# A change to a kernel

A Trainium2 kernel in raw Bass. Each change is traced through the code before it is run; then its result is given, and at the end why.

## The inputs

From the reference program:

~~~python
D_MODEL = 1024
BATCH = 1
SEQ = 256
DEPTH = 2
CHUNK = 64
N_A = DEPTH // 2
N_B = DEPTH - N_A
N_DENSE = (DEPTH + 1) // 2
N_MOE = DEPTH // 2
GMLP_CHUNK = 128
A_FFN = 6 * D_MODEL
A_HALF = A_FFN // 2
A_GROUPS = 8
A_GROUP_DIM = A_HALF // A_GROUPS
B_HEAD_DIM = 64
B_HEADS = D_MODEL // B_HEAD_DIM
Q_BLOCK = 128
D_FF = ((8 * D_MODEL // 3 + 255) // 256) * 256
N_EXPERTS = 8
TOP_K = 2
D_EXPERT = 7 * D_MODEL // 2
RMS_EPS = 1e-6
NEG_INF = -1e30
HEAD_DIM = 64
ROT_DIM = HEAD_DIM // 4
ROPE_THETA = 500000.0
DIL_GROUPS = ((128, 1), (512, 4), (2048, 16))
HEADS_PER_DIL_GROUP = 2
N_HEADS_A = len(DIL_GROUPS) * HEADS_PER_DIL_GROUP
N_HEADS_B = 6
N_HEADS_M = 4
MOBA_BLOCK = 256
MOBA_TOPK = 3
MOBA_Q_CHUNK = 32
N_MEM = 256
D_FF_2 = 4 * D_MODEL
N_BRANCH = 3
WIDTH_A = N_HEADS_A * HEAD_DIM
WIDTH_A_OUT = HEADS_PER_DIL_GROUP * HEAD_DIM
WIDTH_B = N_HEADS_B * HEAD_DIM
WIDTH_M = N_HEADS_M * HEAD_DIM
D_IN = 3 * WIDTH_A + 3 * WIDTH_B + WIDTH_M + N_BRANCH * D_MODEL
def setup_inputs(seed=0):
    out = dict(first_inputs(seed))
    for name, value in second_inputs(seed + 1).items():
        if name != "x":
            out[name + "_2"] = value
    return out
def setup_inputs(seed=0):
    import zlib
    import numpy as np
    out = dict(_drawn_inputs(seed))
    spreads = {}
    factors = {'a_v_norm_g': 3.173,
     'kv_norm_g': 8.0,
     'kv_b_f': 3.658,
     'k_norm_g': 3.925,
     'b_norm_g': 4.478,
     'q_norm_g': 8.0,
     'norm_mix_2': 3.945,
     'norm_mem_2': 8.0}
    for name, (base, spread) in spreads.items():
        noise = np.random.default_rng([zlib.crc32(name.encode()), seed]).standard_normal(out[name].shape)
        drawn = base * np.exp(spread * noise) if base else spread * noise
        out[name] = jnp.asarray(drawn.astype(out[name].dtype))
    for name, factor in factors.items():
        out[name] = (out[name] * factor).astype(out[name].dtype)
    return out
~~~

## The kernel

This version passes the check below. Parts that the changes do not touch are left out, as marked.

~~~python
from contextlib import ExitStack
import concourse.bass as bass
from concourse import mybir
F32 = mybir.dt.float32
F32R = mybir.dt.float32r
BF16 = mybir.dt.bfloat16
I32 = mybir.dt.int32
U32 = mybir.dt.uint32
ALU = mybir.AluOpType
ACT = mybir.ActivationFunctionType
AX = mybir.AxisListType
P = 128
S = 256
NT = S // P
D = 1024
KC = D // P
BANK = 512
EPS = 1e-6
DEPTH = 2
# ... lines 20 to 23 left out
NA = A_HALF // BANK
D_FF = 2816
NF = D_FF // 256
HEADS = D // HD
N_EXP = 8
D_EXP = 3584
NS = D_EXP // BANK
SLOTS = P
# ... lines 32 to 40 left out
UNIT = 2048
# ... lines 42 to 44 left out
C_ID, C_TRI, C_IOTA, C_ONES, C_COS = 0, 128, 256, 384, 640
# ... lines 46 to 49 left out
G_M = 40
G_K, G_Q, G_BF, G_L = 48, 49, 50, 51
N_SML = G_L + DEPTH * 3 * KC
# ... lines 53 to 101 left out
    last = [None, None]
# ... lines 103 to 114 left out
H_NUM = {k: n for n, k in enumerate(H_FIRST + H_LAYER)}
N_HL = len(H_LAYER)
PROJ = {k: n for n, k in enumerate([("av", c) for c in range(NA)] + QKVG + [("in", c) for c in range(NQ)] + [("mk", 0)]
                                   + [("in", NQ + c) for c in GATES])}
N_PL = NQ + NG + 1
HID = {k: n for n, k in enumerate([("au", c) for c in range(NA)] + [("fu", c) for c in range(NF)]
# ... lines 121 to 127 stand in the diff
    keys = []
    for g in range(N_STEP):
        keys += [("up", g, j) for j in range(4)]
        if g >= 1:
            keys += [("dn", g - 1, i) for i in range(2)]
# ... lines 133 to 135 left out
EU = {k: n for n, k in enumerate(EXPERT)}
# ... lines 137 to 165 left out
        out.append((t, m))
    return out
ITEMS1, ITEMS2 = items_first(), items_layer()
BESIDE1 = [[0], [1], [2], [3], [4, 6], [5], [7]]
# ... lines 170 to 176 stand in the diff
        def sb(name, shape, dt=F32):
            return ctx.enter_context(nc.sbuf_tensor(name, shape, dt))
        def sem(name):
            return ctx.enter_context(nc.semaphore(name))
# ... lines 181 to 184 left out
        xr = sb("xr", [P, NT, D])
        x_hi = sb("x_hi", [P, KC, S], F32R)
        x_lo = sb("x_lo", [P, KC, S], F32R)
        t_hi = sb("t_hi", [P, KC, S], F32R)
        t_lo = sb("t_lo", [P, KC, S], F32R)
        gu = sb("gu", [P, NT, BANK])
        pr = sb("pr", [P, NT, BANK])
# ... lines 192 to 195 left out
        sml = sb("sml", [P, N_SML])
# ... lines 197 to 203 left out
        sd = sb("sd", [P, 2 * HEADS])
# ... lines 205 to 210 left out
        npass_i = sb("npass_i", [P, 1], I32)
        ident = cst[:, C_ID:C_ID + P]
        tri = cst[:, C_TRI:C_TRI + P]
        iota = cst[:, C_IOTA:C_IOTA + P]
# ... lines 215 to 218 left out
        def slab(n, width=NT * D, at=0):
            return arena[:, n * NT * D + at:n * NT * D + at + width]
        v_a = slab(0, NT * A_HALF).rearrange("p (t n) -> p t n", t=NT)
        gv_b = slab(3, A_HALF)
        wsT = slab(4, A_GROUPS * P, at=D).rearrange("p (g i) -> p g i", g=A_GROUPS)
        ws = slab(5, A_GROUPS * P).rearrange("p (g j) -> p g j", g=A_GROUPS)
        wsr = slab(5).rearrange("p (t g i) -> p t g i", t=NT, g=A_GROUPS)
        k_t = slab(0).rearrange("p (t n) -> p t n", t=NT)
        v_t = slab(1).rearrange("p (t n) -> p t n", t=NT)
        q_t = slab(2).rearrange("p (t n) -> p t n", t=NT)
        gate_t = slab(3).rearrange("p (t n) -> p t n", t=NT)
        sq_t = slab(4).rearrange("p (t n) -> p t n", t=NT)
        sel = slab(5).rearrange("p (h j) -> p h j", h=HEADS)
        fz = sq_t[:, 0, 0:S]
        fa = sq_t[:, 0, S:2 * S]
# ... lines 234 to 240 stand in the diff
        ye = slab(1, D)
        lg = slab(1, NT * 8, at=D).rearrange("p (t n) -> p t n", t=NT)
        mx8 = slab(1, NT * 8, at=D + 16).rearrange("p (t n) -> p t n", t=NT)
        mi8 = slab(1, NT * 8, at=D + 32).bitcast(U32).rearrange("p (t n) -> p t n", t=NT)
        mif = slab(1, NT * 8, at=D + 48).rearrange("p (t n) -> p t n", t=NT)
        gw = slab(1, NT * 4, at=D + 64).rearrange("p (t n) -> p t n", t=NT)
        one1 = slab(1, NT * 8, at=D + 80).rearrange("p (t n) -> p t n", t=NT)
        chosen = slab(1, NT * 8, at=D + 96).rearrange("p (t n) -> p t n", t=NT)
        gate1 = slab(1, NT * 8, at=D + 112).rearrange("p (t n) -> p t n", t=NT)
        gate2 = slab(1, NT * 8, at=D + 128).rearrange("p (t n) -> p t n", t=NT)
        gates = slab(1, NT * 16, at=D + 144).rearrange("p (t n) -> p t n", t=NT)
        place = slab(1, NT * 16, at=D + 176).rearrange("p (t n) -> p t n", t=NT)
        most = slab(1, 2, at=D + 208)
# ... lines 254 to 258 left out
        gfin = slab(0, D)
        Y = ctx.enter_context(nc.psum_tensor("Y", [P, 4, BANK], F32))
        U = ctx.enter_context(nc.psum_tensor("U", [P, 2, BANK], F32))
# ... lines 262 to 268 left out
        side = [Y[:, NT + t, :] for t in range(NT)]
        def branch_banks(br):
            return {0: [Y[:, 0, :], Y[:, 1, :]], 2: [U[:, 0, :], U[:, 1, :]], 1: [Y[:, 2, :], Y[:, 3, :]]}[br]
        def tokens(e):
            return slice(e % 2 * SLOTS, (e % 2 + 1) * SLOTS)
# ... lines 274 to 277 left out
        s_const = sem("s_const")
        s_x = sem("s_x")
        s_mask = sem("s_mask")
        s_wsp = sem("s_wsp")
# ... lines 282 to 288 stand in the diff
        s_bf = sem("s_bf")
        loaded = [sem(f"loaded{i}") for i in range(RING)]
        hi_ready = sem("hi_ready")
        lo_ready = sem("lo_ready")
        unit_used = sem("unit_used")
# ... lines 294 to 299 left out
        y_tile = sem("y_tile")
        xr_ready = sem("xr_ready")
# ... lines 302 to 307 left out
        h_done = sem("h_done")
        v_step = sem("v_step")
# ... lines 310 to 330 left out
        r_diff = sem("r_diff")
        r_exp = sem("r_exp")
        r_chosen = sem("r_chosen")
        r_place = sem("r_place")
        r_done = sem("r_done")
        e_loaded = [sem(f"e_loaded{i}") for i in range(E_RAW)]
        e_hi = sem("e_hi")
# ... lines 338 to 343 stand in the diff
        e_turn = sem("e_turn")
        e_comb = sem("e_comb")
        e_silu = sem("e_silu")
        e_hid = sem("e_hid")
# ... lines 348 to 353 left out
        e_pass = sem("e_pass")
        s_out = sem("s_out")
        block = ctx.enter_context(nc.Block())
        def used(key, l=None):
            n = UNITS[key] + 1
            return n if l is None else l * N_LAYER + n
        def filled(key, l=None):
            n = T_NUM[key] + 1
            return n if l is None else l * N_TL + n
        def split(key, l=None):
            n = H_NUM[key] + 1
            return n if l is None else l * N_HL + n
        def proj(key, l=None):
            n = PROJ[key] + 1
            return n if l is None else l * N_PL + n
        def hid(key, l=None):
            n = HID[key] + 1
            return n if l is None else l * NU + n
        def norm_no(key, l=None):
            n = NORMS[key] + 1
            return n if l is None else l * 3 + n
        def xr_no(key, l=None):
            n = XRS[key] + 1
            return n if l is None else l * 2 + n
        def rs_no(key, l=None):
            n = LATE[key] + 1
            return n if l is None else l * 3 + n
        def h_no(stage, t, l=None):
            n = H_STAGE[stage] * NT + t + 1
            return n if l is None else l * (2 * NT) + n
# ... lines 384 to 388 left out
        def late(key, t):
            return rsn[:, LATE[key], t:t + 1]
        def sums_no(key, l=None):
            n = ["ad", "fd", "bo", "wo", "md"].index(key) + 1
            return n if l is None else l * 2 + n
# ... lines 394 to 407 left out
        def _(sp):
            sp.dma_start(h[:, :, :], x.rearrange("b (t p) d -> p (b t) d", p=P)).then_inc(s_x, 16)
            sp.dma_start(cst[:, :], cst_d).then_inc(s_const, 16)
            sp.dma_start(sml[:, :], sml_d).then_inc(s_const, 16)
            for u in range(N_FIRST):
                if u >= RING:
                    sp.wait_ge(lo_ready, u + 1 - RING)
                sp.dma_start(raw[:, unit_slot(u), :], w_first[u]).then_inc(loaded[unit_slot(u)], 16)
            sp.wait_ge(xr_ready, xr_no("O"))
            sp.sem_inc(e_lo, E_RAW)
            npass = sp.alloc_register("npass")
            with sp.Fori(0, npass) as ps:
                base = sp.snap(ps * N_EU)
                for k in range(N_EU):
                    if k == E_RAW - RING:
                        sp.wait_ge(lo_ready, N_FIRST)
                    sp.wait_ge(e_lo, base + (k + 1))
                    sp.dma_start(e_raw(k), w_expert[k]).then_inc(e_loaded[k % E_RAW], 16)
                sp.wait_ge(r_done, 1)
                sp.reg_load(npass, npass_i[0:1, 0:1])
            passes = sp.value_load(npass_i[0:1, 0:1], min_val=1, max_val=2)
            units = sp.snap(passes * N_EU + E_RAW)
            sp.wait_ge(e_lo, units)
            for l in range(DEPTH):
                for u in range(N_FIRST, N_FIRST + N_LAYER):
                    if u == N_FIRST + RING:
                        sp.wait_ge(h_done, h_no("X", 1, l))
                        sp.dma_start(memr, mem.rearrange("b (t p) d -> p (b t) d", p=P)).then_inc(s_mem, 16)
# ... lines 436 to 442 stand in the diff
        def _(pool):
            pool.dma_start(mask_f, masks_d).then_inc(s_mask, 16)
            pool.dma_start(ws, a_w_spatial[0].rearrange("g i j -> i g j")).then_inc(s_wsp, 16)
            pool.dma_start(gv_b, gv_d.partition_broadcast(P)).then_inc(s_gv, 16)
# ... lines 447 to 454 stand in the diff
        def _(act):
            at = [0]
            def hi(u, l=None):
                s = unit_slot(u)
                n = LANDED[u]
                act.wait_ge(loaded[s], n if l is None else l * (N_LAYER // RING * 16) + n)
                if u >= RING:
                    n = u + 1 - RING
                    act.wait_ge(unit_used, n if l is None else l * N_LAYER + n)
                act.activation(w_hi[:, s, :], raw[:, s, :], ACT.Copy).then_inc(hi_ready, 1)
            def ahead(key, l=None):
                end = N_FIRST if l is None else N_FIRST + N_LAYER
                while at[0] < min(UNITS[key] + AHEAD + 1, end):
                    hi(at[0], l)
                    at[0] += 1
            def root(key, n, l=None):
                act.wait_ge(n_var, norm_no(key, l))
                act.activation(sd[:, 0:n], var[:, 0:n], ACT.Sqrt).then_inc(n_sd, 1)
                if key in LATE:
                    act.wait_ge(rs_ready, rs_no(key, l))
            def split_rows(name, dest, gain, l=None, groups=4, start=0):
                for g in range(start, groups):
                    act.wait_ge(t_filled, filled((name, g), l))
                    b = T_BANK[name, g]
                    t, k0, tok = token_tile(g)
                    if gain is None:
                        last = act.activation(dest[:, k0:k0 + 4, tok], T[:, b, :].rearrange("p (k n) -> p k n", k=4), ACT.Copy)
                    else:
                        for i in range(4):
                            last = act.activation(dest[:, k0 + i, tok], T[:, b, i * P:(i + 1) * P], ACT.Copy,
                                                  scale=gain[:, k0 + i:k0 + i + 1])
                    last.then_inc(t_split, 1)
            def split_moved(name, dest, gain, before, last, after, l=None):
                ahead(before, l)
                split_rows(name, dest, gain, l, groups=2)
                ahead(last, l)
                ahead(after, l)
                split_rows(name, dest, gain, l, start=2)
            def gains(c):
                return sml[:, c:c + KC]
            def evac(key, dest, func, banks, norm, l=None):
                ahead((*key, 1), l)
                act.wait_ge(unit_used, used((*key, 1), l))
# ... lines 498 to 500 left out
            def hidden(key, func, norm, l=None, width=BANK):
# ... lines 502 to 505 left out
                act.wait_ge(unit_used, used((*key, 1), l))
# ... lines 507 to 523 left out
            def split_hidden(key, chunks, l=None):
                buf = key[1] % 2
                for b in range(chunks // 2):
# ... lines 527 to 529 left out
                    act.activation(d.rearrange("p k n -> p (k n)"), T[:, T_BANK[k], :], ACT.Copy).then_inc(t_split, 1)
            def split_o0(dest, chunks, l=None):
                act.wait_ge(o0_turned, 1 if l is None else l + 2)
                for g in range(2):
                    k = slice(4 * g, min(4 * g + 4, chunks))
                    n = k.stop - k.start
                    act.activation(dest[:, k, 0:P], Y[:, g, 0:n * P].rearrange("p (k n) -> p k n", k=n),
                                   ACT.Copy).then_inc(o0_hi, 1)
# ... lines 538 to 556 left out
            def pT_copy(i, l):
                act.wait_ge(p_turned, item_no(i, l))
                act.activation(pT_sb[:, 0:BANK], U[:, 0, :], ACT.Copy).then_inc(pT_a, 1)
# ... lines 560 to 569 left out
            def spatial():
                for j in range(1, NT * A_GROUPS, 2):
                    t, g = j // A_GROUPS, j % A_GROUPS
                    act.wait_ge(t_filled, filled(("sp", j)))
                    act.activation(v_a[:, t, g * A_GD:(g + 1) * A_GD], T[:, T_BANK["sp", j], 0:A_GD], ACT.Identity,
                                   bias=sml[:, G_BT + g:G_BT + g + 1]).then_inc(sp_a, 1)
# ... lines 576 to 603 left out
            def beside1(i):
                if i in (-1, 3):
                    evac_part(QKVG[{-1: 5, 3: 6}[i]], side)
                if i == 4:
                    act.wait_ge(bi_tile0, 1)
                    act.activation(gate_t[:, 0, BANK:2 * BANK], side[0], ACT.Sigmoid,
                                   scale=late("KV", 0)).then_inc(gate_tile0, 1)
                if AHEAD1[i + 1]:
                    ahead(AHEAD1[i + 1])
            softmax(ITEMS1, beside1)
            ahead(("bi", 3, 1))
# ... lines 615 to 630 stand in the diff
                last.then_inc(e_y, 1)
            npass = act.alloc_register("npass")
            with act.Fori(0, npass) as ps:
                gath0 = act.snap(ps * (2 * N_EXP))
                base = act.snap(ps * N_EU)
# ... lines 636 to 638 left out
                def e_hi_next():
# ... lines 640 to 643 left out
                    act.activation(w_hi[:, s, :], e_raw(k), ACT.Copy).then_inc(e_hi, 1)
# ... lines 645 to 654 left out
                for g in range(N_STEP):
# ... lines 656 to 664 left out
                    act.activation(gu[:, 0, :], U[:, 0, :], ACT.Silu).then_inc(e_silu, 1)
# ... lines 666 to 668 left out
                    act.activation(t_hi[:, 4 * (g % 2):4 * (g % 2) + 4, 0:SLOTS],
                                   T[:, g % 2, :].rearrange("p (k n) -> p k n", k=4), ACT.Copy).then_inc(e_thi, 1)
# ... lines 671 to 673 left out
                act.wait_ge(r_done, 1)
# ... lines 675 to 678 left out
            for l in range(DEPTH):
# ... lines 680 to 713 left out
                act.activation(t_hi[:, 0:4, P:S], T[:, 0, :].rearrange("p (k n) -> p k n", k=4), ACT.Copy).then_inc(t_split, 1)
                act.wait_ge(t_filled, filled(("oT2", 3), l))
                act.activation(t_hi[:, 4:6, P:S], T[:, 1, 0:S].rearrange("p (k n) -> p k n", k=2), ACT.Copy).then_inc(t_split, 1)
# ... lines 717 to 725 left out
            for t in range(NT):
                act.wait_ge(n_var, norm_no("X") + DEPTH * 3 + t)
                act.activation(sd[:, t:t + 1], var[:, t:t + 1], ACT.Sqrt).then_inc(n_sd, 1)
        @block.vector
        def _(dve):
            at = [0]
            steps = [0]
            def order(ins):
                steps[0] += 1
                ins.then_inc(v_step, 1)
                dve.wait_ge(v_step, steps[0])
            def lo(u, l=None):
                s = unit_slot(u)
                dve.wait_ge(hi_ready, u + 1 if l is None else l * N_LAYER + (u + 1))
                dve.tensor_tensor(w_lo[:, s, :], raw[:, s, :], w_hi[:, s, :].bitcast(F32), ALU.subtract).then_inc(lo_ready, 1)
            def ahead(key, l=None):
                end = N_FIRST if l is None else N_FIRST + N_LAYER
# ... lines 743 to 753 stand in the diff
                dve.wait_ge(n_sd, norm_no(key, l))
                refine(NT, rsn[:, LATE[key], :]).then_inc(rs_ready, 1)
            def inverse(n, key, l=None):
                dve.wait_ge(n_sd, norm_no(key, l))
                order(refine(n, rs[:, 0:n]))
            def refine(n, dest, start=0):
                c = slice(start, start + n)
                order(dve.reciprocal(rs[:, c], sd[:, c]))
                order(dve.tensor_tensor(sd[:, c], rs[:, c], rs[:, c], ALU.mult))
                order(dve.tensor_tensor(sd[:, c], sd[:, c], var[:, c], ALU.mult))
                order(dve.tensor_scalar(sd[:, c], sd[:, c], -0.5, 1.5, ALU.mult, ALU.add))
                return dve.tensor_tensor(dest, rs[:, c], sd[:, c], ALU.mult)
            def split_rows(name, hi_d, lo_d, gain, l=None, groups=4, start=0):
                for g in range(start, groups):
                    dve.wait_ge(t_split, split((name, g), l))
                    b = T_BANK[name, g]
                    t, k0, tok = token_tile(g)
                    if gain is None:
                        last = dve.tensor_tensor(lo_d[:, k0:k0 + 4, tok], T[:, b, :].rearrange("p (k n) -> p k n", k=4),
                                                 hi_d[:, k0:k0 + 4, tok].bitcast(F32), ALU.subtract)
                    else:
                        for i in range(4):
                            last = dve.scalar_tensor_tensor(lo_d[:, k0 + i, tok], T[:, b, i * P:(i + 1) * P],
                                                            gain[:, k0 + i:k0 + i + 1], hi_d[:, k0 + i, tok].bitcast(F32),
                                                            ALU.mult, ALU.subtract)
                    last.then_inc(t_done, 1)
            def split_o0(hi_d, lo_d, chunks, l=None):
                for g in range(2):
# ... lines 782 to 784 left out
                    dve.tensor_tensor(lo_d[:, k, 0:P], Y[:, g, 0:n * P].rearrange("p (k n) -> p k n", k=n),
                                      hi_d[:, k, 0:P].bitcast(F32), ALU.subtract).then_inc(o0_done, 1)
            def gains(c):
                return sml[:, c:c + KC]
# ... lines 789 to 813 left out
            def split_hidden(key, chunks, l=None):
                buf = key[1] % 2
                for b in range(chunks // 2):
# ... lines 817 to 819 left out
                    dve.tensor_tensor(t_lo[:, sl, :].rearrange("p k n -> p (k n)"), T[:, T_BANK[k], :],
                                      t_hi[:, sl, :].rearrange("p k n -> p (k n)").bitcast(F32),
                                      ALU.subtract).then_inc(t_done, 1)
            def add_and_split(before, key, after, name, gain, l=None):
                ahead(before, l)
                dve.wait_ge(y_tile, sums_no(key[0], l))
                add_tile(0).then_inc(h_done, 1)
                split_rows(name, x_hi, x_lo, gain, l, groups=2)
                dve.wait_ge(unit_used, used(key, l))
                add_tile(1).then_inc(h_done, 1)
                ahead(key, l)
                split_rows(name, x_hi, x_lo, gain, l, start=2)
                ahead(after, l)
            def add_tile(t):
                for n in range(2):
                    hs = h[:, t, n * BANK:(n + 1) * BANK]
                    last = dve.tensor_tensor(hs, hs, Y[:, 2 * t + n, :], ALU.add)
                return last
            def after_h(stage, l=None):
                dve.wait_ge(h_done, h_no(stage, NT - 1, l))
            def softmax(items, beside, finish, l=None):
                for i in range(-1, len(items)):
                    if i >= 0:
                        n = sum(len(o[1]) for o in items[i][1]) * P
                        dve.wait_ge(p_turned, item_no(i, l))
                        dve.tensor_copy(pT_sb[:, BANK:n], U[:, 1, 0:n - BANK]).then_inc(pT_v, 1)
                    if i + 1 < len(items):
# ... lines 847 to 849 left out
                        dve.tensor_reduce(nmx[:, (i + 1) % 2, 0:len(outs)],
                                          logit_bank[:, 0:len(outs) * w].rearrange("p (o w) -> p o w", w=w),
                                          AX.X, ALU.max, negate=True).then_inc(mx_ready, 1)
# ... lines 853 to 896 left out
            dve.tensor_scalar(var[:, 0:NT], ss[:, :], 1.0 / A_HALF, EPS, ALU.mult, ALU.add).then_inc(n_var, 1)
            inverse(NT, "V")
            for t in range(NT):
                dve.tensor_scalar(wsr[:, t, :, :].rearrange("p g i -> p (g i)"), wsT[:, :, :].rearrange("p g i -> p (g i)"),
                                  rs[:, t:t + 1], None, ALU.mult).then_inc(v_ready, 1)
            ahead(("au", 0, 1))
            for j in range(0, NT * A_GROUPS, 2):
                t, g = j // A_GROUPS, j % A_GROUPS
                dve.wait_ge(t_filled, filled(("sp", j)))
                dve.tensor_scalar(v_a[:, t, g * A_GD:(g + 1) * A_GD], T[:, T_BANK["sp", j], 0:A_GD],
                                  sml[:, G_BT + g:G_BT + g + 1], None, ALU.add).then_inc(sp_v, 1)
# ... lines 908 to 926 left out
            dve.tensor_tensor(wr2[:, :, N_EXP:2 * N_EXP], wr[:, :, :], wr2[:, :, 0:N_EXP].bitcast(F32),
                              ALU.subtract).then_inc(r_wr, 1)
            def head_norm(rows, key, after):
# ... lines 930 to 934 left out
                dve.tensor_scalar(var[:, :], var[:, :], 1.0 / HD, EPS, ALU.mult, ALU.add).then_inc(n_var, 1)
# ... lines 936 to 955 left out
            dve.tensor_tensor(fz[0:HEADS, :], T[0:HEADS, 0, 0:S], fe[0:HEADS, :], ALU.mult).then_inc(t_done, 1)
# ... lines 957 to 962 left out
            dve.tensor_scalar(fa[0:HEADS, :], fe[0:HEADS, :], 1.0, None, ALU.add).then_inc(f_z, 1)
            for g in range(4):
                dve.wait_ge(t_filled, filled(("kT", g)))
                dve.tensor_scalar(kT[:, 2 * g:2 * g + 2, :].rearrange("p k n -> p (k n)"), T[:, T_BANK["kT", g], :],
                                  sml[:, G_K:G_K + 1], None, ALU.mult).then_inc(t_done, 1)
            dve.wait_ge(f_e, 2)
            order(dve.scalar_tensor_tensor(fa[0:HEADS, :], fz[0:HEADS, :], 0.0, fe[0:HEADS, :], ALU.min, ALU.subtract))
            dve.tensor_tensor_scan(ncum[0:HEADS, :], ones2[0:HEADS, :], fa[0:HEADS, :], 0.0, ALU.mult, ALU.subtract).then_inc(ncum_ready, 1)
# ... lines 971 to 981 left out
            def output_gate(t):
                dve.tensor_tensor(xr[:, t, :], xr[:, t, :], gate_t[:, t, :], ALU.mult).then_inc(xr_ready, 1)
# ... lines 984 to 992 left out
                    output_gate(0)
            softmax(ITEMS1, beside1, finish1)
            dve.wait_ge(o_done, o_no(1))
            dve.wait_ge(proj_out, proj(("bi", 3)))
# ... lines 997 to 1023 stand in the diff
            order(last)
# ... lines 1025 to 1030 stand in the diff
            order(dve.tensor_tensor(gw[:, :, 3:4], gw[:, :, 1:2], gw[:, :, 2:3], ALU.mult))
            for t in range(NT):
# ... lines 1033 to 1067 stand in the diff
                gath0 = dve.snap(ps * (2 * N_EXP))
                scat0 = dve.snap(ps * (N_EXP * E_SCAT))
                k = 0
                def e_lo_next():
                    nonlocal k
                    s = unit_slot(k)
                    dve.wait_ge(e_hi, base + (k + 1))
                    dve.tensor_tensor(w_lo[:, s, :], e_raw(k), w_hi[:, s, :].bitcast(F32), ALU.subtract).then_inc(e_lo, 1)
# ... lines 1076 to 1083 left out
                for g in range(N_STEP):
# ... lines 1085 to 1087 left out
                    dve.tensor_tensor(pr[:, 0, :], gu[:, 0, :], U[:, 1, :], ALU.mult).then_inc(e_hid, 1)
# ... lines 1089 to 1092 left out
                    dve.tensor_tensor(t_lo[:, sl, 0:SLOTS], T[:, g % 2, :].rearrange("p (k n) -> p k n", k=4),
                                      t_hi[:, sl, 0:SLOTS].bitcast(F32), ALU.subtract).then_inc(e_tlo, 1)
                    if s in (1, 2):
                        for j in (2 * s - 2, 2 * s - 1):
                            put_back(j, scat0 + (e * E_SCAT + j + 1), in_loop)
                    if s == 3:
                        dve.wait_ge(e_turn, n0 + (e + 1))
# ... lines 1100 to 1110 stand in the diff
                    while at[0] < u:
                        lo(at[0], l)
                        at[0] += 1
                lo_until(N_FIRST + AHEAD - 1)
                if l == 0:
                    dve.wait_ge(e_scat, npass * (N_EXP * E_SCAT) + E_SCAT // 2)
                dve.wait_ge(y_tile, l * 2 + sums_no("bo"))
                add_tile(0).then_inc(h_done, 1)
                split_rows("nX", x_hi, x_lo, layer_gain(l, 0), l, groups=2)
                if l == 0:
                    dve.wait_ge(e_scat, npass * (N_EXP * E_SCAT) + E_SCAT)
                dve.wait_ge(unit_used, l * N_LAYER + N_FIRST)
                add_tile(1).then_inc(h_done, 1)
# ... lines 1124 to 1172 left out
                for g, n in ((2, 4), (3, 2)):
                    dve.wait_ge(t_split, split(("oT2", g), l))
                    k = slice(4 * (g - 2), 4 * (g - 2) + n)
                    dve.tensor_tensor(t_lo[:, k, P:S], T[:, g % 2, 0:n * P].rearrange("p (k n) -> p k n", k=n),
                                      t_hi[:, k, P:S].bitcast(F32), ALU.subtract).then_inc(t_done, 1)
# ... lines 1178 to 1182 left out
                def branch_sums(br, t):
                    if (br, t) == (1, 1):
                        dve.wait_ge(unit_used, used(("pj", 2), l))
# ... lines 1186 to 1191 left out
                def all_branches(t):
                    branch_sums(1, t)
                    dve.wait_ge(branch, pj_no(1, t, l))
                    dve.tensor_tensor(xr[:, t, :], xr[:, t, :], gat[:, t, D:2 * D], ALU.add).then_inc(xr_ready, 1)
# ... lines 1196 to 1214 left out
            dve.wait_ge(y_tile, DEPTH * 2 + sums_no("bo"))
            for t in range(NT):
                if t == 1:
                    dve.wait_ge(unit_used, N_FIRST + DEPTH * N_LAYER)
                add_tile(t).then_inc(h_done, 1)
                dve.wait_ge(h_done, h_no("X", t, DEPTH))
# ... lines 1221 to 1223 left out
                dve.tensor_scalar(var[:, one], ss[:, one], 1.0 / D, EPS, ALU.mult, ALU.add).then_inc(n_var, 1)
                dve.wait_ge(n_sd, norm_no("X") + DEPTH * 3 + t)
# ... lines 1226 to 1228 left out
                dve.scalar_tensor_tensor(xr[:, t, :], h[:, t, :], rs[:, one], gfin, ALU.mult, ALU.mult).then_inc(xr_ready, 1)
        @block.tensor
        def _(pe):
# ... lines 1232 to 1235 left out
            def up_unit(key, hf, banks, a_hi, a_lo, l=None):
                pe.wait_ge(lo_ready, used((*key, hf), l))
                for t in range(NT):
                    last = up_tile(key, hf, t, banks, a_hi, a_lo)
                last.then_inc(unit_used, 1)
            def up_moved(key, banks, name, rows, ready, l=None):
                for t, hf in ((0, 0), (0, 1), (1, 0), (1, 1)):
# ... lines 1243 to 1245 left out
                    pe.wait_ge(lo_ready, used((*key, hf), l))
                    pe.wait_ge(t_done, filled((name, 2 * t + hf), l))
                    last = up_tile(key, hf, t, banks, x_hi, x_lo)
                    if t == 1:
                        last.then_inc(unit_used, 1)
# ... lines 1251 to 1253 left out
            def h_tile(stage, l=None):
                return lambda t: pe.wait_ge(h_done, h_no(stage, t, l))
# ... lines 1256 to 1271 left out
            def beside_half(key, hf, t, a_hi, a_lo, l=None, signal=None):
                if t == 0:
                    if hf == 0:
                        pe.wait_ge(proj_out, proj(key, l) - 1)
                    pe.wait_ge(lo_ready, used((*key, hf), l))
                last = up_tile(key, hf, t, side, a_hi, a_lo)
                if t == NT - 1:
                    last.then_inc(unit_used, 1)
# ... lines 1280 to 1290 left out
            def down(key, a_hi, a_lo, first, final, l=None):
                pe.wait_ge(lo_ready, used(key, l))
                for t in range(NT):
                    last = down_tile(key, t, a_hi, a_lo, first, final)
                last.then_inc(unit_used, 1)
            def down_last_two(keys, parts, between, l=None):
                for t in range(NT):
                    for m, key in enumerate(keys):
                        if t == 0:
                            pe.wait_ge(lo_ready, used(key, l))
                        last = down_tile(key, t, *parts[m], False, m == 1)
                        if t == 1:
                            last.then_inc(unit_used, 1)
# ... lines 1304 to 1391 left out
            def turn_o0(chunks, l=None):
                pe.wait_ge(*((xr_ready, xr_no("O0")) if l is None else (o_done, o_no(0, l))))
# ... lines 1394 to 1504 left out
            o_tile = lambda t: pe.wait_ge(xr_ready, xr_no("O"))
            out_moved("bo", "oT", xr, o_tile, lambda: turn_first("nM", h, h_tile("B")), beside_first=True)
            pe.wait_ge(r_wr, 1)
            for t in range(NT):
                if t == 1:
                    h_tile("B")(1)
                    turn_rows("nM", h, start=2)
                pe.wait_ge(t_done, filled(("nM", 2 * t + 1)))
                for n, part in enumerate((x_hi, x_lo)):
                    for kc in range(KC):
                        last = pe.matmul(U[:, t, 0:2 * N_EXP], part[:, kc, t * P:(t + 1) * P], wr2[:, kc, :],
                                         start=n == 0 and kc == 0, stop=n == 1 and kc == KC - 1)
            last.then_inc(r_logits, 1)
            pe.wait_ge(r_chosen, 1)
            pe.matmul(U[:, 0, 16:16 + N_EXP], tri, chosen[:, 0, :], start=True, stop=True)
            pe.matmul(U[:, 1, 16:16 + N_EXP], ones, chosen[:, 0, :], start=True, stop=False)
# ... lines 1521 to 1527 stand in the diff
                    kc = 4 * b + q
                    for t in range(NT):
                        last = pe.matmul(Y[:, 3 - b, q * SLOTS:(q + 1) * SLOTS], xr[:, t, kc * P:(kc + 1) * P], disp[:, t, :],
                                         start=t == 0, stop=t == NT - 1)
                last.then_inc(e_gath, 1)
            def put_back(j, bank):
                t, n = j // 2, j % 2
                pe.matmul(bank, comb[:, t * P:(t + 1) * P], ye[:, n * BANK:(n + 1) * BANK],
                          start=True, stop=True).then_inc(e_scat, 1)
            npass = pe.alloc_register("npass")
            with pe.Fori(0, npass) as ps:
                disp0 = pe.snap(ps * N_EXP)
                n0 = pe.snap(ps * N_EXP)
# ... lines 1541 to 1546 left out
                def e_up(g):
                    if g >= 1:
                        pe.wait_ge(e_hid, step0 + g)
                    if g % NS == 0:
                        pe.wait_ge(e_glo, gath0 + (2 * (g // NS) + 2))
# ... lines 1552 to 1562 left out
                def e_down(g, units):
                    e, s = g // NS, g % NS
                    if s == 0 and 0 in units:
                        pe.wait_ge(e_y, n0 + (e + 1))
# ... lines 1567 to 1578 left out
                for g in range(N_STEP):
# ... lines 1580 to 1583 left out
                    if s == 1:
                        pe.wait_ge(e_comb, n0 + (e + 1))
                    if s in (1, 2):
                        for j in (2 * s - 2, 2 * s - 1):
                            if s == 2:
                                pe.wait_ge(e_add, scat0 + (e * E_SCAT + j - 1))
# ... lines 1590 to 1595 stand in the diff
                    if s in (4, 5) and e + 1 < N_EXP:
                        if s == 5:
                            pe.wait_ge(e_comb, n0 + (e + 2))
                        gather(s - 4, disp0 + (e + 2))
                    pe.wait_ge(e_hid, step0 + (g + 1))
                    for q in range(4):
                        last = pe.transpose(T[:, g % 2, q * P:(q + 1) * P], pr[:, 0, q * P:(q + 1) * P], ident)
# ... lines 1603 to 1606 left out
                pe.wait_ge(r_done, 1)
                pe.reg_load(npass, npass_i[0:1, 0:1])
            passes = pe.value_load(npass_i[0:1, 0:1], min_val=1, max_val=2)
            pe.wait_ge(e_y, passes * N_EXP + 1)
            pe.wait_ge(e_comb, passes * N_EXP + 1)
            pe.wait_ge(e_glo, passes * (2 * N_EXP))
            for j in range(E_SCAT):
                put_back(j, Y[:, j, :])
            for l in range(DEPTH):
# ... lines 1616 to 1627 left out
                def gates(b):
# ... lines 1629 to 1666 left out
                y_rows = lambda t, l=l: pe.wait_ge(xr_ready, xr_no(("Y0", "Y")[t], l))
                def branch_part(kc, t):
# ... lines 1669 to 1673 left out
                    if t == 0 and q == 0:
                        pe.wait_ge(lo_ready, used(u, l))
# ... lines 1676 to 1681 left out
                    if t == 1 and q == 1:
                        last.then_inc(unit_used, 1)
# ... lines 1684 to 1717 left out
def laid_out(np, a):
# ... lines 1719 to 1725 left out
    src = {"av": a_in[NA:], "au": a_in[:NA], "ad": rows(a["a_w_out"][0]).reshape(NA, 2, P, UNIT), "fu": both(a["f_w_in"][0]),
# ... lines 1727 to 1729 left out
    for u, key in enumerate(FIRST):
# ... lines 1731 to 1739 left out
    for l in range(DEPTH):
        proj = np.concatenate([a["w_proj_a_2"][l], a["w_proj_m_2"][l], a["w_proj_b_2"][l]], axis=0)
        src = {"in": cols(a["w_in_2"][l]), "mk": cols(a["w_mem_kv_2"][l]), "pj": rows(proj), "wo": rows(a["w_out_2"][l]),
               "mu": cols(a["w_up_2"][l]), "md": rows(a["w_down_2"][l]).reshape(NU, 2, P, UNIT)}
        for u, key in enumerate(LAYER):
            layer[l, u] = src[key[0]][key[1:]]
    return first, expert, layer
def kernel(**inputs):
# ... lines 1748 to 1752 left out
    sml = np.zeros((P, N_SML), f32)
    for at, name in ((G_A, "a_norm_g"), (G_F, "f_norm_g"), (G_KV, "kv_norm_g"), (G_B, "b_norm_g"), (G_M, "m_norm_g")):
        sml[:, at:at + KC] = a[name].reshape(KC, P).T
    sml[:, G_BT:G_BT + A_GROUPS] = a["a_b_spatial"][0].T
    sml[:, G_K] = np.tile(a["k_norm_g"], 2)
    sml[:, G_Q] = np.tile(a["q_norm_g"][0], 2)
    sml[0:HEADS, G_BF] = a["kv_b_f"]
    for l in range(DEPTH):
        for j, name in enumerate(("norm_mix_2", "norm_mem_2", "norm_mlp_2")):
            at = G_L + (l * 3 + j) * KC
            sml[:, at:at + KC] = a[name][l].reshape(KC, P).T
# ... lines 1764 to 1770 stand in the diff
    args, feeds = [], {}
    for name, v in arrays.items():
        feeds[f"in_{name}"] = v
        args.append(nc.dram_tensor(f"in_{name}", v.shape, mybir.dt.from_np(v.dtype), kind="ExternalInput").ap())
    out = nc.dram_tensor("out", (1, S, D), F32, kind="ExternalOutput").ap()
    program(nc, *args, out)
    return run_bass_kernel_spmd(nc, [feeds], core_ids=[0]).results[0]["out"]
~~~

## The check

Each version is built for the chip and then run in the instruction-level simulator with its race detector on. The run must end, and the outputs must be finite and agree with the reference within bounds. A version can fail by a data race, a semaphore race, a deadlock, NaN or inf, wrong values, a read of memory that it has not written, or a refusal by the build. The simulator fills memory that was never written with NaN and refuses most reads of bytes that still belong to an earlier tile. The race detector takes semaphore waits and drains, with what follows from them, as order. Queue order serves between TensorE's matmuls and transposes, except in the row-tile case below; on another engine it does not order a compute instruction's write after an earlier compute instruction's read, whatever the distance. It also counts as data races, when nothing orders them, two engines on one PSUM bank and 32-partition quadrant, reads included; two matmuls from different row tiles of one tiling mode into one bank and quadrant; and two Pool instructions in which different Q7 cores both read or both write the same 16 partitions, the cores being counted from each operand's start partition. A wait on an engine's compute instruction covers its earlier compute instructions. Most reads of SBUF or PSUM bytes last written under another tensor's name are refused, padding included.

## Change 1, to the kernel above

~~~diff
--- before.py
+++ after.py
@@ -121,7 +121,7 @@
                                   + [("mu", c) for c in range(NU)])}
 NORMS = {k: n for n, k in enumerate(["A", "V", "F", "KV", "K", "Q", "M", "X", "Mem", "U"])}
 LATE = {k: n for n, k in enumerate(["A", "F", "KV", "M", "X", "Mem", "U"])}
-XRS = {k: n for n, k in enumerate(["O0", "O", "M", "Y0", "Y"])}
+XRS = {k: n for n, k in enumerate(["O0", "O", "Y0", "Y"])}
 H_STAGE = {k: n for n, k in enumerate(["A", "F", "B", "X", "U"])}
 N_STEP = N_EXP * NS
 def expert_units():
@@ -170,7 +170,7 @@
 AHEAD1 = [("bi", 2, 0), ("bi", 2, 0), ("bi", 2, 1), ("bi", 2, 1), ("bi", 3, 0), None, None]
 BESIDE2 = [[6, 7], [8, 9], [10, 11], [12, 13], [14, 15], [16, 17], [18, 19], [20], [21]]
 N_I1, N_I2 = len(ITEMS1), len(ITEMS2)
-def program(nc, x, mem, cst_d, masks_d, sml_d, gv_d, gm_d, gfin_d, a_w_spatial, kv_f, m_w_router, w_first, w_expert,
+def program(nc, x, mem, cst_d, masks_d, sml_d, gv_d, gfin_d, a_w_spatial, kv_f, m_w_router, w_first, w_expert,
             w_layer, out):
     ctx = ExitStack()
     with ctx:
@@ -234,7 +234,6 @@
         fe = sq_t[:, 0, 2 * S:3 * S]
         ncum = sq_t[:, 1, 0:S]
         diag = pr[:, :, 0:P]
-        gm_b = slab(0, D)
         disp = slab(0, NT * SLOTS, at=D).rearrange("p (t n) -> p t n", t=NT)
         dispg = slab(0, NT * SLOTS, at=D + 256).rearrange("p (t n) -> p t n", t=NT)
         comb = slab(0, S, at=D + 512)
@@ -282,7 +281,7 @@
         s_gv = sem("s_gv")
         s_wf = sem("s_wf")
         s_wr = sem("s_wr")
-        s_gm = sem("s_gm")
+        xr_copied = sem("xr_copied")
         s_mem = sem("s_mem")
         s_gfin = sem("s_gfin")
         s_zero = sem("s_zero")
@@ -338,6 +337,7 @@
         e_lo = sem("e_lo")
         e_used = sem("e_used")
         e_disp = sem("e_disp")
+        e_gates = sem("e_gates")
         e_gath = sem("e_gath")
         e_ghi = sem("e_ghi")
         e_glo = sem("e_glo")
@@ -436,7 +436,7 @@
                     sp.wait_ge(lo_ready, l * N_LAYER + (u + 1 - RING))
                     sp.dma_start(raw[:, unit_slot(u), :], w_layer[l, u - N_FIRST]).then_inc(loaded[unit_slot(u)], 16)
             for t in range(NT):
-                sp.wait_ge(xr_ready, xr_no("M") + DEPTH * 2 + t + 1)
+                sp.wait_ge(xr_ready, xr_no("O") + DEPTH * 2 + t + 1)
                 sp.dma_start(out[0, t * P:(t + 1) * P, :], xr[:, t, :]).then_inc(s_out, 16)
             sp.wait_ge(s_out, NT * 16)
         @block.gpsimd
@@ -447,8 +447,6 @@
             pool.dma_start(wf[:, :, :], kv_f.rearrange("(kc p) n -> p kc n", p=P)).then_inc(s_wf, 16)
             pool.dma_start(wr[:, :, :], m_w_router[0].rearrange("(kc p) n -> p kc n", p=P)).then_inc(s_wr, 16)
             pool.memset(qz[:, :, :], 0.0).then_inc(s_zero, 1)
-            pool.wait_ge(xr_ready, xr_no("O"))
-            pool.dma_start(gm_b, gm_d.partition_broadcast(P)).then_inc(s_gm, 16)
             pool.wait_ge(o_done, o_no(1, DEPTH - 1))
             pool.dma_start(gfin, gfin_d.partition_broadcast(P)).then_inc(s_gfin, 16)
         @block.scalar
@@ -615,16 +613,28 @@
             act.wait_ge(unit_used, used(("bi", 3, 1)))
             act.activation(gate_t[:, 1, BANK:2 * BANK], side[1], ACT.Sigmoid, scale=late("KV", 1)).then_inc(proj_out, 1)
             split_rows("oT", x_hi, None, start=2)
-            split_moved("nM", x_hi, gains(G_M), ("bo", 2), ("bo", 3), ("bo", 3))
+            def keep_rows(t):
+                act.wait_ge(h_done, h_no("B", t))
+                act.activation(xr[:, t, :], h[:, t, :], ACT.Copy).then_inc(xr_copied, 1)
+            ahead(("bo", 2))
+            split_rows("nM", x_hi, gains(G_M), groups=2)
+            ahead(("bo", 3))
+            keep_rows(0)
+            split_rows("nM", x_hi, gains(G_M), start=2)
             root("M", NT)
+            keep_rows(1)
             act.wait_ge(r_diff, 1)
             act.activation(gw[:, :, 1:2], gw[:, :, 0:1], ACT.Exp).then_inc(r_exp, 1)
+            act.activation(sd[:, 0:1], gw[:, 0, 0:1], ACT.Silu)
             act.wait_ge(unit_used, N_FIRST)
             act.sem_inc(e_used, RING)
             def gather_hi(e, b, n):
                 act.wait_ge(e_gath, n)
-                act.activation(x_hi[:, 4 * b:4 * b + 4, tokens(e)], Y[:, 3 - b, :].rearrange("p (k n) -> p k n", k=4),
-                               ACT.Copy).then_inc(e_ghi, 1)
+                for i in range(4):
+                    k = 4 * b + i
+                    last = act.activation(x_hi[:, k, tokens(e)], Y[:, 3 - b, i * SLOTS:(i + 1) * SLOTS], ACT.Copy,
+                                          scale=sml[:, G_M + k:G_M + k + 1])
+                last.then_inc(e_ghi, 1)
             def output():
                 for n in range(2):
                     last = act.activation(ye[:, n * BANK:(n + 1) * BANK], Y[:, n, :], ACT.Copy)
@@ -743,11 +753,15 @@
                 while at[0] < min(UNITS[key] + AHEAD + 1, end):
                     lo(at[0], l)
                     at[0] += 1
-            def row_scale(src, key, l=None):
+            def square_sums(src, scratch):
                 for t in range(NT):
-                    last = dve.scalar_tensor_tensor(xr[:, t, :], src[:, t, :], 1.0, src[:, t, :], ALU.mult, ALU.mult,
+                    last = dve.scalar_tensor_tensor(scratch(t), src[:, t, :], 1.0, src[:, t, :], ALU.mult, ALU.mult,
                                                     accum_out=ss[:, t:t + 1])
                 order(last)
+            def row_scale(src, key, l=None):
+                square_sums(src, lambda t: xr[:, t, :])
+                row_factors(key, l)
+            def row_factors(key, l=None):
                 dve.tensor_scalar(var[:, 0:NT], ss[:, 0:NT], 1.0 / D, EPS, ALU.mult, ALU.add).then_inc(n_var, 1)
                 if key not in LATE:
                     return inverse(NT, key, l)
@@ -997,27 +1011,28 @@
             output_gate(1)
             ahead(("bi", 3, 1))
             split_rows("oT", x_hi, x_lo, None, start=2)
-            add_and_split(("bo", 2), ("bo", 3), ("bo", 3), "nM", gains(G_M))
+            ahead(("bo", 2))
+            dve.wait_ge(y_tile, sums_no("bo"))
+            add_tile(0).then_inc(h_done, 1)
+            split_rows("nM", x_hi, x_lo, gains(G_M), groups=2)
+            dve.wait_ge(unit_used, used(("bo", 3)))
+            add_tile(1).then_inc(h_done, 1)
+            ahead(("bo", 3))
             after_h("B")
-            row_scale(h, "M")
+            square_sums(h, lambda t: (gu, pr)[t][:, :, :].rearrange("p t n -> p (t n)"))
+            split_rows("nM", x_hi, x_lo, gains(G_M), start=2)
+            row_factors("M")
+            dve.memset(comb, 0.0).then_inc(e_comb, 1)
             dve.wait_ge(rs_ready, rs_no("M"))
-            dve.wait_ge(s_gm, 16)
-            for t in range(NT):
-                last = dve.scalar_tensor_tensor(xr[:, t, :], h[:, t, :], late("M", t), gm_b, ALU.mult, ALU.mult)
-            last.then_inc(xr_ready, 1)
             dve.wait_ge(r_logits, 1)
             order(dve.tensor_copy(lg, U[:, :, N_EXP:2 * N_EXP]))
             order(dve.tensor_tensor(lg, U[:, :, 0:N_EXP], lg, ALU.add))
-            for t in range(NT):
-                last = dve.tensor_scalar(lg[:, t, :], lg[:, t, :], late("M", t), None, ALU.mult)
-            order(last)
             for t in range(NT):
                 last = dve.max(mx8[:, t, :], lg[:, t, :])
             order(last)
             for t in range(NT):
                 last = dve.max_index(mi8[:, t, :], mx8[:, t, :], lg[:, t, :])
             order(last)
-            dve.tensor_tensor(gw[:, :, 0:1], mx8[:, :, 1:2], mx8[:, :, 0:1], ALU.subtract).then_inc(r_diff, 1)
             order(dve.tensor_copy(mif, mi8))
             for t in range(NT):
                 last = dve.tensor_scalar(one1[:, t, :], iota8, mif[:, t, 0:1], None, ALU.is_equal)
@@ -1025,6 +1040,27 @@
             for t in range(NT):
                 last = dve.scalar_tensor_tensor(chosen[:, t, :], iota8, mif[:, t, 1:2], one1[:, t, :], ALU.is_equal, ALU.add)
             last.then_inc(r_chosen, 1)
+            for t in range(NT):
+                last = dve.scalar_tensor_tensor(gw[:, t, 0:1], mx8[:, t, 1:2], mx8[:, t, 0:1], late("M", t),
+                                                ALU.subtract, ALU.mult)
+            last.then_inc(r_diff, 1)
+            def dispatch(e):
+                for t in range(NT):
+                    last = dve.tensor_scalar(disp[:, t, :], iota, place[:, t, e:e + 1], late("M", t), ALU.is_equal, ALU.mult)
+                last.then_inc(e_disp, 1)
+            def dispatch_gates(e):
+                for t in range(NT):
+                    last = dve.tensor_scalar(dispg[:, t, :], iota, place[:, t, e:e + 1], gates[:, t, e:e + 1],
+                                             ALU.is_equal, ALU.mult)
+                last.then_inc(e_gates, 1)
+            dve.wait_ge(r_chosen, 1)
+            dve.wait_ge(r_place, 1)
+            order(dve.tensor_reduce(most[:, 0:1], U[:, 0, 32:32 + N_EXP], AX.X, ALU.max))
+            order(dve.tensor_scalar(most[:, 1:2], most[:, 0:1], SLOTS + 0.5, 1.0, ALU.is_gt, ALU.add))
+            dve.tensor_copy(npass_i[:, :], most[:, 1:2]).then_inc(r_done, 1)
+            order(dve.scalar_tensor_tensor(place[:, :, 0:N_EXP], U[:, :, 16:16 + N_EXP], 1.0, chosen, ALU.add, ALU.mult))
+            order(dve.tensor_scalar(place[:, :, 0:N_EXP], place[:, :, 0:N_EXP], -1.0, None, ALU.add))
+            dispatch(0)
             dve.wait_ge(r_exp, 1)
             order(dve.tensor_scalar(gw[:, :, 2:3], gw[:, :, 1:2], 1.0, None, ALU.add))
             order(dve.reciprocal(gw[:, :, 2:3], gw[:, :, 2:3]))
@@ -1033,35 +1069,24 @@
                 dve.tensor_scalar(gate1[:, t, :], iota8, mif[:, t, 0:1], gw[:, t, 2:3], ALU.is_equal, ALU.mult)
                 last = dve.tensor_scalar(gate2[:, t, :], iota8, mif[:, t, 1:2], gw[:, t, 3:4], ALU.is_equal, ALU.mult)
             order(last)
-            order(dve.memset(gates, 0.0))
-            dve.memset(place, -1.0)
-            dve.memset(comb, 0.0).then_inc(e_comb, 1)
             order(dve.tensor_tensor(gates[:, :, 0:N_EXP], gate1, gate2, ALU.add))
-            dve.wait_ge(r_place, 1)
-            order(dve.scalar_tensor_tensor(place[:, :, 0:N_EXP], U[:, :, 16:16 + N_EXP], 1.0, chosen, ALU.add, ALU.mult))
-            dve.tensor_scalar(place[:, :, 0:N_EXP], place[:, :, 0:N_EXP], -1.0, None, ALU.add)
-            order(dve.tensor_reduce(most[:, 0:1], U[:, 0, 32:32 + N_EXP], AX.X, ALU.max))
-            order(dve.tensor_scalar(most[:, 1:2], most[:, 0:1], SLOTS + 0.5, 1.0, ALU.is_gt, ALU.add))
-            dve.tensor_copy(npass_i[:, :], most[:, 1:2]).then_inc(r_done, 1)
+            dispatch_gates(0)
             dve.wait_ge(r_done, 1)
             npass = dve.value_load(npass_i[0:1, 0:1], min_val=1, max_val=2)
-            def dispatch(e):
-                for t in range(NT):
-                    col = place[:, t, e:e + 1]
-                    dve.tensor_scalar(disp[:, t, :], iota, col, None, ALU.is_equal)
-                    last = dve.tensor_scalar(dispg[:, t, :], iota, col, gates[:, t, e:e + 1], ALU.is_equal, ALU.mult)
-                last.then_inc(e_disp, 1)
             def gather_lo(e, b, n):
                 dve.wait_ge(e_ghi, n)
-                dve.tensor_tensor(x_lo[:, 4 * b:4 * b + 4, tokens(e)], Y[:, 3 - b, :].rearrange("p (k n) -> p k n", k=4),
-                                  x_hi[:, 4 * b:4 * b + 4, tokens(e)].bitcast(F32), ALU.subtract).then_inc(e_glo, 1)
+                for i in range(4):
+                    k = 4 * b + i
+                    last = dve.scalar_tensor_tensor(x_lo[:, k, tokens(e)], Y[:, 3 - b, i * SLOTS:(i + 1) * SLOTS],
+                                                    sml[:, G_M + k:G_M + k + 1], x_hi[:, k, tokens(e)].bitcast(F32),
+                                                    ALU.mult, ALU.subtract)
+                last.then_inc(e_glo, 1)
             def put_back(j, n, banks):
                 dve.wait_ge(e_scat, n)
                 hs = h[:, j // 2, j % 2 * BANK:(j % 2 + 1) * BANK]
                 dve.tensor_tensor(hs, hs, banks[j], ALU.add).then_inc(e_add, 1)
             in_loop = [Y[:, 2, :], Y[:, 3, :], Y[:, 2, :], Y[:, 3, :]]
             with dve.Fori(0, npass) as ps:
-                dispatch(0)
                 n0 = dve.snap(ps * N_EXP)
                 base = dve.snap(ps * N_EU)
                 step0 = dve.snap(ps * N_STEP)
@@ -1100,11 +1125,15 @@
                         dve.tensor_copy(comb, Y[:, 2, 0:S]).then_inc(e_comb, 1)
                         if e + 1 < N_EXP:
                             dispatch(e + 1)
+                            dispatch_gates(e + 1)
                     if s in (4, 5) and e + 1 < N_EXP:
                         gather_lo(e + 1, s - 4, gath0 + (2 * (e + 1) + s - 3))
                 e_ahead(N_EU)
-                dve.tensor_scalar(place, place, -float(SLOTS), None, ALU.add).then_inc(e_pass, 1)
+                order_pass = dve.tensor_scalar(place[:, :, 0:N_EXP], place[:, :, 0:N_EXP], -float(SLOTS), None, ALU.add)
+                order_pass.then_inc(e_pass, 1)
                 dve.wait_ge(e_pass, ps + 1)
+                dispatch(0)
+                dispatch_gates(0)
             for l in range(DEPTH):
                 at[0] = max(at[0], N_FIRST) if l == 0 else at[0] - N_LAYER
                 def lo_until(u):
@@ -1521,7 +1550,7 @@
             pe.matmul(U[:, 1, 16:16 + N_EXP], tri, chosen[:, 1, :], start=False, stop=True)
             pe.matmul(U[:, 0, 32:32 + N_EXP], ones, chosen[:, 0, :], start=True, stop=False)
             pe.matmul(U[:, 0, 32:32 + N_EXP], ones, chosen[:, 1, :], start=False, stop=True).then_inc(r_place, 1)
-            pe.wait_ge(xr_ready, xr_no("M"))
+            pe.wait_ge(xr_copied, NT)
             def gather(b, disp_no):
                 pe.wait_ge(e_disp, disp_no)
                 for q in range(4):
@@ -1590,6 +1619,7 @@
                             put_back(j, Y[:, 2 + j % 2, :])
                     if s == 3:
                         pe.wait_ge(e_add, scat0 + (e * E_SCAT + 4))
+                        pe.wait_ge(e_gates, n0 + (e + 1))
                         for t in range(NT):
                             last = pe.transpose(Y[:, 2, t * P:(t + 1) * P], dispg[:, t, :], ident)
                         last.then_inc(e_turn, 1)
@@ -1764,7 +1794,7 @@
     first, expert, layer = laid_out(np, a)
     cst, masks = constants(np)
     arrays = {"x": a["x"], "mem": a["mem_2"], "cst": cst, "masks": masks, "sml": sml, "gv": a["a_v_norm_g"].reshape(-1),
-              "gm": a["m_norm_g"].reshape(-1), "gfin": a["norm_final_2"], "a_w_spatial": a["a_w_spatial"],
+              "gfin": a["norm_final_2"], "a_w_spatial": a["a_w_spatial"],
               "kv_f": np.ascontiguousarray(a["kv_w"][:, 2 * D:]), "m_w_router": a["m_w_router"],
               "w_first": first, "w_expert": expert, "w_layer": layer}
     nc = bacc.Bacc("TRN2", target_bir_lowering=False, num_devices=1)
~~~

### Trace

1. Hunks in order.
 - `XRS` drops "M", so Y0 becomes 3 and Y becomes 4.
 - `gm_d`, `gm_b` (slab 0), `s_gm` and the Pool DMA with its wait go; semaphores `xr_copied` and `e_gates` come.
 - SP's output wait is rebased on `xr_no("O")`.
 - ACT: `keep_rows` copies h to xr; a Silu writes `sd[:, 0:1]`; `gather_hi` becomes four scaled copies from Y banks 3 and 2.
 - DVE: `row_scale` is split; the squares of "M" go to gu and pr; the comb memset moves earlier; logits stay unscaled; `gw` column 0 is scaled instead; the memsets of `gates` and `place` go.
 - DVE: `dispatch` splits into disp (`e_disp`) and dispg (`e_gates`); expert 0's call moves ahead of the loop and to the pass end; `gather_lo` applies the gain.
 - PE: waits `xr_copied` NT and `e_gates`.

2. `xr_ready` counts. O0 and O give 2, and the removed increment was the third. Each layer gives two. Layer 0 waits for 3 and 4, layer 1 for 5 and 6. SP's last waits are 2+4+t+1 = 7 and 8, met by the final norm's two increments. All are DVE increments in sequence, so the numbering agrees.

3. Does `keep_rows` overwrite xr while PE still reads it? Tile 0 is written after ACT passed `t_filled` for nM groups 0 and 1, PE work that follows bo's tile 0, for which xr tile 0 had to be turned. Tile 1 waits `h_done` for B tile 1, behind DVE's `unit_used` wait on ("bo", 3), the end of PE's bo work. The read of h follows `add_tile`'s increment. Later writes of h come from DVE's `put_back`, which needs `e_scat`, and PE reaches that only past `pe.wait_ge(xr_copied, NT)`. That wait closes both the xr read and the h overwrite.

4. Could the new ACT and DVE order lock? ACT: nM groups 0 and 1, bo weights, `keep_rows(0)`, groups 2 and 3, `root("M")`, `keep_rows(1)`. DVE: add tile 0, groups 0 and 1, add tile 1, bo weights, squares, groups 2 and 3, `row_factors`. ACT's `n_var` wait comes after it issued the splits DVE needs; DVE's `n_sd` wait is met by root's Sqrt; root's `rs_ready` by refine. PE's logits need only `t_done` and `r_wr`. `xr_copied` reaches 2 with nothing from the gather required. No cycle.

5. Scratch in gu and pr. Each is [P, 2, 512], rearranged to 1024 columns, matching `src[:, t, :]`. Who still reads the old bytes? PE readers of pr (the fu transposes and `diag` among them) lie before bo, and DVE has waited `unit_used` for ("bo", 3). The one printed gu reader is DVE's product in the expert loop, which comes after the squares. Next writers: ACT's Silu into `gu[:, 0, :]` sits behind the e_up chain, gated by `e_glo`; DVE's write of pr follows its own waits. `order(last)` covers both `ss` sums before var reads them. Some gu and pr uses are left out.

6. The Silu on `sd[:, 0:1]`. Its input, `gw[:, 0, 0:1]`, was waited for through `r_diff`. Refine read sd on DVE; `root` waited `rs_ready`, on refine's last instruction. Later DVE refines wait for a fresh Sqrt, and ACT passes waits that follow its own `e_ghi` before that Sqrt. gw column 0 has no later router write; Exp writes column 1.

7. Router values. Dividing out a positive per-token factor does not alter max or index. `gw` becomes (second − first) × rstd, the old difference. The operands are [P, 1] fp32, with `late("M", t)` guarded by DVE's `rs_ready` wait. `last.then_inc(r_diff, 1)` covers both tiles. mif is ordered, one1 is followed by `order(last)`, and chosen is covered by DVE's wait on `r_chosen`.

8. Removed memsets: are columns 8 to 15 of `place` or `gates` read? Printed uses take `e:e + 1` with e from 0 to 7, and the pass update now names `0:N_EXP`. Columns 0 to 7 are fully written: place by `scalar_tensor_tensor` then −1, gates by the add. An unchosen expert gives 0 − 1 = −1, which matches no iota entry.

9. U banks. DVE's logit reads precede `r_chosen`, which PE awaits before the tri and ones matmuls. DVE touches only SBUF between `r_chosen` and `r_place`, then reads U[:, 0] and U[:, 1]. PE's next U write is `e_up`, behind `e_glo`, a later DVE increment. The Trainium skill's PSUM page calls for ordering by bank and quadrant, and these semaphores give it.

10. comb memset earlier: comb is slab 0, columns D+512 to D+767, inside old k_t. k_t's PE readers precede attention and bo, which DVE has waited through. PE's first comb use waits `e_comb` 1, this memset. The dropped `s_gm` wait guarded only gm_b, in columns 0 to D−1.

11. `e_disp` counts. Before the loop: 1. Pass 0: e = 0 to 6 raise it to 8, the pass end to 9. Pass 1 wants disp0+1 = 9, then up to 16; it ends at 17. `e_gates` follows the same run: turn 0 waits 1, turn 3 waits 4, turn 7 waits 8, pass 1's first turn waits 9. A surplus increment at the end meets no wait.

12. Overwriting disp and dispg. At s == 3 DVE waits `e_turn`; PE's gather of e came before that transpose, so disp is free, and dispg was just read by the transpose. The pass-end calls follow `e_turn` of e = 7, with gather(7) done at e = 6. place's subtraction follows `e_turn` 8, for which PE waited on `e_gates` 8, the last read of place. `dve.wait_ge(e_pass, ps + 1)` orders the new dispatch behind the subtraction.

13. The extra dispatch after the last pass writes slab 0 late. Does a layer buffer collide? The memr DMA waits `h_done` of X tile 1, a later DVE instruction, which covers it. ACT's layer outputs depend on PE work that waits for DVE's nX splits. The left-out layer aliases are not all visible. rsn column "M" is distinct from X, Mem and U, so the surplus read of `late("M")` meets no writer.

14. Gather values. disp holds rstd at the selected slot, xr holds h, and the copy multiplies by `G_M` per d: h·rstd·gain, as before. dispg keeps the gate alone, so comb is not scaled by rstd. x_lo is Y·gain − x_hi, with in0 in PSUM and the other operands in SBUF, so only one tensor input is from PSUM. Both loops increment on the fourth instruction. `gather_lo` waits `e_ghi`, so ACT and DVE do not meet on the Y bank. ACT's rewrite of x_hi lies behind `e_gath`, after `e_disp` and therefore after DVE's nM splits, and after PE's logits.

15. Y banks 3 and 2 at the first gather: `add_tile(1)` read them on DVE, earlier than dispatch(0), for which PE waits by `e_disp`. At s == 5 `e_comb` n0+(e+2) still guards Y[:, 2]. Splitting out `e_gates` removes nothing here, since dispatch(e+1) still follows the comb copy.

16. Weighing: no fault found. The riskiest new accesses are the ACT write of xr with its read of h, closed by `xr_copied` and the nM waits, and the pass-end dispatch, closed by `e_turn` and `e_pass`. Residual risk lies in left-out uses of gu, pr and slab 0. The forecast is that the version will pass.

Verdict before the run: it passes the check (chance of passing: 86 in 100).

### Result

The version passed the check. It also gave the right result on a Trainium2 chip.

## Why change 1 passed

A near version failed with a data race:

~~~text
RaceCondition: Single-core race (core 0)
WRITE(gu) without proper synchronization with prior op WRITE(gu) which is DVE instruction #373, but this WRITE is only synchronized with DVE instructions through #372.
Prior Instruction I-6350 : DVE TensorScalarPtr wait:S[h_done]>=6 out=[dt.float32@gu_set:[[1024, 128], [1, 1024]], dt.float32@ss_set:[[2, 128], [1, 1]]] in=[dt.float32@h_set:[[2048, 128], [1, 1024]], 1, dt.float32@h_set:[[2048, 128], [1, 1024]]] op0=AluOpType.mult reverse0=False op1=AluOpType.mult reverse1=False apply_transpose=False is_tensor_scalar_addr=False is_scalar_tensor_tensor=True is_tensor_tensor_scan=False negate_second_output=False 
[cut]
~~~

From that version to this one:

~~~diff
--- before.py
+++ after.py
@@ -1020,5 +1020,5 @@
             ahead(("bo", 3))
             after_h("B")
-            square_sums(h, lambda t: gu[:, :, :].rearrange("p t n -> p (t n)"))
+            square_sums(h, lambda t: (gu, pr)[t][:, :, :].rearrange("p t n -> p (t n)"))
             split_rows("nM", x_hi, x_lo, gains(G_M), start=2)
             row_factors("M")
~~~

The place most easily broken was the new scratch for the "M" squares. `square_sums` issues two back-to-back VectorE writes with no wait between; `order(last)` comes after the second. `lambda t: (gu, pr)[t][:, :, :]...` gives them separate buffers, `gu` for t = 0 and `pr` for t = 1, and each accumulates into its own `ss` column. That one wait then covers both before `var` is computed.

The near version differs in that line alone: both trips wrote `gu`. Its message names a `WRITE(gu)` after a prior `WRITE(gu)`, DVE instruction #373, with synchronization only through #372. The prior op, I-6350, waits `h_done>=6`, which is `h_no("B", 1)` = 2·2+1+1, multiplies h by h into 1024 columns of `gu` and accumulates into one `ss` element. It is therefore likely the t = 0 square, and the unshown second write likely t = 1.

The deciding rule comes from the message: queue order on the Vector engine does not order two writes of the same bytes. The Trainium skill's Vector page says a pipeline drain does not make a same-engine read-after-write safe, but does not settle write-after-write. The old scratch, `xr[:, t, :]`, kept the rows apart too. What the near version would do on the chip: not run.

The trace in hindsight. Step 5 came closest: it put the squares in `gu` and `pr` and closed the `ss` sums with `order(last)`. It never asked whether the two scratch rows could overlap, which is the hazard the near run shows, and step 16 named other accesses as riskiest.

Step 4 is false in "PE's logits need only `t_done` and `r_wr`": the printed loop also runs `h_tile("B")(1)`, a wait for `h_done` at 6. DVE issues that increment before the squares, so no cycle follows.

The counts 7 and 8 for SP, and 8, 9 and 17 for `e_disp`, recount correctly. Steps 5, 10 and 13 rested partly on left-out uses of `gu`, `pr` and slab 0; the pass settles those doubts for the checker.

To carry over. When a loop's discarded VectorE output moves to new scratch, check that successive trips write different bytes or have a wait between them; a wait after the last trip does not order the writes among themselves.
